# Expert phase: the overflow path moves into the third quad's gate stream, with its PSUM banks and the deferred combine adjusted

A Trainium2 kernel in Tile, reviewed for correctness before it was run.

## The reference

~~~python
import jax, jax.numpy as jnp
from jax import lax
import numpy as np
D_MODEL = 1024
BATCH = 1
SEQ = 256
DEPTH = 2
GRID_W = 64
CTX_LEN = 256
D_MIX = D_MODEL
POOL_WINDOWS = (2, 4, 8, 16)
POOL_GROUPS = len(POOL_WINDOWS)
POOL_WIDTH = D_MIX // 4
POOL_GC = POOL_WIDTH // POOL_GROUPS
HEAD_DIM = 64
N_HEADS = (D_MIX // 2) // HEAD_DIM
N_KV_HEADS = 2
GQA_GROUP = N_HEADS // N_KV_HEADS
ATTN_WIDTH = N_HEADS * HEAD_DIM
KV_WIDTH = N_KV_HEADS * HEAD_DIM
WINDOW = 128
BLOCK = 128
ROPE_BASE = 10000.0
FOUR_WIDTH = D_MIX - POOL_WIDTH - ATTN_WIDTH
FOUR_GROUPS = 4
FOUR_GC = FOUR_WIDTH // FOUR_GROUPS
POOL_OFF = 0
Q_OFF = POOL_OFF + POOL_WIDTH
K_OFF = Q_OFF + ATTN_WIDTH
V_OFF = K_OFF + KV_WIDTH
FOUR_OFF = V_OFF + KV_WIDTH
IN_WIDTH = FOUR_OFF + FOUR_WIDTH
N_EXPERT_GROUPS = 4
EXPERTS_PER_GROUP = 4
N_EXPERTS = N_EXPERT_GROUPS * EXPERTS_PER_GROUP
TOP_K_IN_GROUP = 2
D_EXPERT = D_MODEL // 2
EPS = 1e-6
NEG_INF = -1e30
kernel_name = "hybrid_pool_swa_fourier_hmoe_dit"
def rms_norm(x, g):
    xf = x.astype(jnp.float32)
    y = xf * lax.rsqrt(jnp.mean(xf * xf, axis=-1, keepdims=True) + EPS)
    return (y * g.astype(jnp.float32)).astype(x.dtype)
def axial_rope_tables(n_tokens, dtype):
    rows = n_tokens // GRID_W
    r = jnp.broadcast_to(jnp.arange(rows)[:, None], (rows, GRID_W)).reshape(-1).astype(jnp.float32)
    col = jnp.broadcast_to(jnp.arange(GRID_W)[None, :], (rows, GRID_W)).reshape(-1).astype(jnp.float32)
    half = HEAD_DIM // 2
    inv = 1.0 / (ROPE_BASE ** (jnp.arange(0, half, 2, dtype=jnp.float32) / half))
    ar = r[:, None] * inv
    ac = col[:, None] * inv
    ang = jnp.concatenate([ar, ar, ac, ac], axis=-1)
    return jnp.cos(ang).astype(dtype), jnp.sin(ang).astype(dtype)
def apply_axial_rope(x, cos, sin):
    a, b, c, d = jnp.split(x, 4, axis=-1)
    rot = jnp.concatenate([-b, a, -d, c], axis=-1)
    return x * cos[None, :, None, :] + rot * sin[None, :, None, :]
def pool_mixer(u, w, scale):
    B, N, _ = u.shape
    uf = u.astype(jnp.float32).reshape(B, N, POOL_GROUPS, POOL_GC)
    cs = jnp.concatenate([jnp.zeros_like(uf[:, :1]), jnp.cumsum(uf, axis=1)], axis=1)
    t = jnp.arange(N)
    outs = []
    for g, win in enumerate(POOL_WINDOWS):
        lo = jnp.clip(t - win // 2, 0, N - 1)
        hi = jnp.clip(t + win // 2 - 1, 0, N - 1)
        cnt = (hi - lo + 1).astype(jnp.float32)
        s = cs[:, hi + 1, g] - cs[:, lo, g]
        outs.append(s / cnt[None, :, None] - uf[:, :, g])
    y = jnp.stack(outs, axis=2).astype(u.dtype)
    y = jnp.einsum('bngc,gcd->bngd', y, w).reshape(B, N, POOL_WIDTH)
    return y * scale
def fourier_mixer(u, w):
    B, N, _ = u.shape
    uf = u.astype(jnp.float32).reshape(B, N, FOUR_GROUPS, FOUR_GC)
    y = jnp.fft.fftn(uf, axes=(1, 3), norm="ortho").real.astype(u.dtype)
    return jnp.einsum('bngc,gcd->bngd', y, w).reshape(B, N, FOUR_WIDTH)
def split_qkv(p, q_g, k_g):
    B, N, _ = p.shape
    q = rms_norm(p[..., Q_OFF:K_OFF].reshape(B, N, N_HEADS, HEAD_DIM), q_g)
    k = rms_norm(p[..., K_OFF:V_OFF].reshape(B, N, N_KV_HEADS, HEAD_DIM), k_g)
    v = p[..., V_OFF:FOUR_OFF].reshape(B, N, N_KV_HEADS, HEAD_DIM)
    return q, k, v
def latent_window_attention(q, k, v, kc, vc, sink):
    B, N = q.shape[:2]
    L = kc.shape[1]
    nb = N // BLOCK
    scale = HEAD_DIM ** -0.5
    qb = q.reshape(B, nb, BLOCK, N_KV_HEADS, GQA_GROUP, HEAD_DIM)
    def band(t):
        tp = jnp.pad(t, ((0, 0), (BLOCK, BLOCK), (0, 0), (0, 0))).reshape(B, nb + 2, BLOCK, N_KV_HEADS, HEAD_DIM)
        return jnp.concatenate([tp[:, :-2], tp[:, 1:-1], tp[:, 2:]], axis=2)
    kw, vw = band(k), band(v)
    s_loc = jnp.einsum('bnqhgd,bnkhd->bnhgqk', qb, kw).astype(jnp.float32) * scale
    qpos = jnp.arange(nb)[:, None, None] * BLOCK + jnp.arange(BLOCK)[None, :, None]
    kpos = (jnp.arange(nb)[:, None, None] - 1) * BLOCK + jnp.arange(3 * BLOCK)[None, None, :]
    valid = (jnp.abs(qpos - kpos) <= WINDOW) & (kpos >= 0) & (kpos < N)
    s_loc = jnp.where(valid[None, :, None, None], s_loc, NEG_INF)
    s_ctx = jnp.einsum('bnqhgd,blhd->bnhgql', qb, kc).astype(jnp.float32) * scale
    s_sink = jnp.broadcast_to(sink.astype(jnp.float32).reshape(1, 1, N_KV_HEADS, GQA_GROUP, 1, 1),
                              s_loc.shape[:-1] + (1,))
    p = jax.nn.softmax(jnp.concatenate([s_loc, s_ctx, s_sink], axis=-1), axis=-1).astype(v.dtype)
    o = (jnp.einsum('bnhgqk,bnkhd->bnqhgd', p[..., :3 * BLOCK], vw)
         + jnp.einsum('bnhgql,blhd->bnqhgd', p[..., 3 * BLOCK:3 * BLOCK + L], vc))
    return o.reshape(B, N, ATTN_WIDTH)
def context_attention(qc, kc, vc, sink):
    B, L = qc.shape[:2]
    scale = HEAD_DIM ** -0.5
    qg = qc.reshape(B, L, N_KV_HEADS, GQA_GROUP, HEAD_DIM)
    s = jnp.einsum('blhgd,bmhd->bhglm', qg, kc).astype(jnp.float32) * scale
    s_sink = jnp.broadcast_to(sink.astype(jnp.float32).reshape(1, N_KV_HEADS, GQA_GROUP, 1, 1), s.shape[:-1] + (1,))
    p = jax.nn.softmax(jnp.concatenate([s, s_sink], axis=-1), axis=-1)[..., :L].astype(vc.dtype)
    return jnp.einsum('bhglm,bmhd->blhgd', p, vc).reshape(B, L, ATTN_WIDTH)
def merge_heads(p, attn_out, pool_w, pool_scale, four_w, w_out):
    pool_out = pool_mixer(p[..., POOL_OFF:Q_OFF], pool_w, pool_scale)
    four_out = fourier_mixer(p[..., FOUR_OFF:IN_WIDTH], four_w)
    return jnp.concatenate([pool_out, attn_out, four_out], axis=-1) @ w_out
def hier_moe(h, w_grp, b_grp, w_rtr, b_rtr, w_gate, w_up, w_down):
    T = h.shape[0]
    p_grp = jax.nn.softmax((h @ w_grp + b_grp).astype(jnp.float32), axis=-1)
    pg, g = lax.top_k(p_grp, 1)
    logits_e = (h @ w_rtr + b_rtr).astype(jnp.float32).reshape(T, N_EXPERT_GROUPS, EXPERTS_PER_GROUP)
    logits_sel = jnp.einsum('tge,tg->te', logits_e, jax.nn.one_hot(g[:, 0], N_EXPERT_GROUPS, dtype=jnp.float32))
    pe, ie = lax.top_k(jax.nn.softmax(logits_sel, axis=-1), TOP_K_IN_GROUP)
    wts = pg * pe / jnp.sum(pe, axis=-1, keepdims=True)
    eid = g * EXPERTS_PER_GROUP + ie
    gates = jnp.sum(jax.nn.one_hot(eid, N_EXPERTS, dtype=jnp.float32) * wts[..., None], axis=1).astype(h.dtype)
    y = jnp.zeros_like(h)
    for e in range(N_EXPERTS):
        a = jax.nn.silu(h @ w_gate[e]) * (h @ w_up[e])
        y = y + gates[:, e:e + 1] * (a @ w_down[e])
    return y
def setup_inputs(seed: int = 0) -> dict:
    key = jax.random.key(seed)
    ks = jax.random.split(key, 24)
    f32 = jnp.float32
    D = D_MODEL
    nrm = lambda k, shape, s: jax.random.normal(k, shape, f32) * s
    return {
        "x": nrm(ks[0], (BATCH, SEQ, D), 1.0),
        "c": nrm(ks[1], (BATCH, D), 1.0),
        "ctx": nrm(ks[2], (BATCH, CTX_LEN, D), 1.0),
        "c_ctx": nrm(ks[3], (D,), 1.0),
        "w_mod": nrm(ks[4], (DEPTH, D, 6 * D), 0.5 * D ** -0.5),
        "b_mod": nrm(ks[5], (DEPTH, 6 * D), 0.02),
        "norm1_g": 1.0 + nrm(ks[6], (DEPTH, D), 0.05),
        "w_in": nrm(ks[7], (DEPTH, D, IN_WIDTH), D ** -0.5),
        "q_norm_g": 1.0 + nrm(ks[8], (DEPTH, HEAD_DIM), 0.05),
        "k_norm_g": 1.0 + nrm(ks[9], (DEPTH, HEAD_DIM), 0.05),
        "attn_sink": nrm(ks[10], (DEPTH, N_HEADS), 0.5),
        "pool_w": nrm(ks[11], (DEPTH, POOL_GROUPS, POOL_GC, POOL_GC), POOL_GC ** -0.5),
        "pool_scale": 1.0 + nrm(ks[12], (DEPTH, POOL_WIDTH), 0.05),
        "four_w": nrm(ks[13], (DEPTH, FOUR_GROUPS, FOUR_GC, FOUR_GC), FOUR_GC ** -0.5),
        "w_out": nrm(ks[14], (DEPTH, D_MIX, D), D_MIX ** -0.5),
        "norm2_g": 1.0 + nrm(ks[15], (DEPTH, D), 0.05),
        "w_grp": nrm(ks[16], (DEPTH, D, N_EXPERT_GROUPS), D ** -0.5),
        "b_grp": nrm(ks[17], (DEPTH, N_EXPERT_GROUPS), 0.01),
        "w_rtr": nrm(ks[18], (DEPTH, D, N_EXPERTS), D ** -0.5),
        "b_rtr": nrm(ks[19], (DEPTH, N_EXPERTS), 0.01),
        "w_gate": nrm(ks[20], (DEPTH, N_EXPERTS, D, D_EXPERT), D ** -0.5),
        "w_up": nrm(ks[21], (DEPTH, N_EXPERTS, D, D_EXPERT), D ** -0.5),
        "w_down": nrm(ks[22], (DEPTH, N_EXPERTS, D_EXPERT, D), D_EXPERT ** -0.5),
    }
def reference(x, c, ctx, c_ctx, w_mod, b_mod, norm1_g, w_in, q_norm_g, k_norm_g, attn_sink,
              pool_w, pool_scale, four_w, w_out, norm2_g, w_grp, b_grp, w_rtr, b_rtr,
              w_gate, w_up, w_down):
    B, N, D = x.shape
    L = ctx.shape[1]
    cos, sin = axial_rope_tables(N, x.dtype)
    s_lat = jax.nn.silu(c)
    s_ctx = jax.nn.silu(c_ctx)
    xc = ctx
    for l in range(DEPTH):
        last = l == DEPTH - 1
        mod = s_lat @ w_mod[l] + b_mod[l]
        sh1, sc1, g1, sh2, sc2, g2 = jnp.split(mod[:, None, :], 6, axis=-1)
        modc = s_ctx @ w_mod[l] + b_mod[l]
        ch1, cs1, cg1, ch2, cs2, cg2 = jnp.split(modc, 6)
        hc = rms_norm(xc, norm1_g[l]) * (1.0 + cs1) + ch1
        if last:
            pkv = hc @ w_in[l][:, K_OFF:FOUR_OFF]
            kc = rms_norm(pkv[..., :KV_WIDTH].reshape(B, L, N_KV_HEADS, HEAD_DIM), k_norm_g[l])
            vc = pkv[..., KV_WIDTH:].reshape(B, L, N_KV_HEADS, HEAD_DIM)
        else:
            pc = hc @ w_in[l]
            qc, kc, vc = split_qkv(pc, q_norm_g[l], k_norm_g[l])
            yc = merge_heads(pc, context_attention(qc, kc, vc, attn_sink[l]),
                             pool_w[l], pool_scale[l], four_w[l], w_out[l])
            xc = xc + cg1 * yc
        h = rms_norm(x, norm1_g[l]) * (1.0 + sc1) + sh1
        p = h @ w_in[l]
        q, k, v = split_qkv(p, q_norm_g[l], k_norm_g[l])
        q = apply_axial_rope(q, cos, sin)
        k = apply_axial_rope(k, cos, sin)
        y = merge_heads(p, latent_window_attention(q, k, v, kc, vc, attn_sink[l]),
                        pool_w[l], pool_scale[l], four_w[l], w_out[l])
        x = x + g1 * y
        h2 = (rms_norm(x, norm2_g[l]) * (1.0 + sc2) + sh2).reshape(B * N, D)
        moe_args = (w_grp[l], b_grp[l], w_rtr[l], b_rtr[l], w_gate[l], w_up[l], w_down[l])
        if last:
            x = x + g2 * hier_moe(h2, *moe_args).reshape(B, N, D)
        else:
            h2c = (rms_norm(xc, norm2_g[l]) * (1.0 + cs2) + ch2).reshape(B * L, D)
            out = hier_moe(jnp.concatenate([h2, h2c], axis=0), *moe_args)
            x = x + g2 * out[:B * N].reshape(B, N, D)
            xc = xc + cg2 * out[B * N:].reshape(B, L, D)
    return x
_drawn_inputs = setup_inputs
def setup_inputs(seed=0):
    import zlib
    import numpy as np
    out = dict(_drawn_inputs(seed))
    spreads = {}
    factors = {'norm1_g': 3.666,
     'q_norm_g': 8.0,
     'k_norm_g': 8.0,
     'attn_sink': 8.0,
     'pool_scale': 4.346,
     'b_grp': 64.0,
     'b_rtr': 36.299,
     'norm2_g': 3.112}
    for name, (base, spread) in spreads.items():
        noise = np.random.default_rng([zlib.crc32(name.encode()), seed]).standard_normal(out[name].shape)
        drawn = base * np.exp(spread * noise) if base else spread * noise
        out[name] = __import__('jax').numpy.asarray(drawn.astype(out[name].dtype))
    for name, factor in factors.items():
        out[name] = (out[name] * factor).astype(out[name].dtype)
    return out
~~~

## The kernel before

This version passed the check below.

Parts that the change does not touch are left out, as marked.

~~~python
import itertools
import math
from contextlib import ExitStack
import numpy as np
import concourse.bacc as bacc
import concourse.bass as bass
import concourse.tile as tile
from concourse import mybir
from concourse.bass_utils import run_bass_kernel_spmd
F32 = mybir.dt.float32
F32R = mybir.dt.float32r
I32 = mybir.dt.int32
BF16 = mybir.dt.bfloat16
AF = mybir.ActivationFunctionType
ALU = mybir.AluOpType
AX = mybir.AxisListType
PSUM = bass.MemoryType.PSUM
P = 128
L = 2
D = 1024
KD = 8
N = 256
T = 512
DE = 512
EPS = 1e-6
NH = 8
SCALE = 0.125
BIGNEG = -8e30
HH = 0
EO = 1, 0, 2
A0, NG, TW = 1, 1, 8
HW = 0
EXTRA = 1
CAP = {0: 96, 1: 64}
YD = 3 * 384
PAR_BMOD, PAR_NG, PAR_WR, PAR_BR, PAR_PSC = 0, 96, 128, 448, 488
PAR_W = 492
CO_ID, CO_ONE, CO_TOK, CO_SLOT, CO_BEFORE, CO_BASE, CO_QUAD, CO_FIRST, CO_ROW = 0, 128, 256, 768, 788, 804, 836, 840, 844
CO_W = 876
MC_ROT, MC_MASK = 0, 512
MC_W = 768
MB_POOL, MB_DFT, MB_CB, MB_PW, MB_FW = 0, 1088, 1600, 1856, 2112
BAND = 136
ML_G, ML_SINK = 0, 128
ML_W = 136
def build(tc, ctx, a, cap=CAP):
    nc = tc.nc
    V, S, G, PE = nc.vector, nc.scalar, nc.gpsimd, nc.tensor
    cst = ctx.enter_context(tc.tile_pool(name="cst", bufs=1))
    ring = ctx.enter_context(tc.tile_pool(name="ring", bufs=5))
    ps = ctx.enter_context(tc.tile_pool(name="ps", bufs=2, space=PSUM))
    dram = ctx.enter_context(tc.tile_pool(name="dram", bufs=1, space=bass.MemoryType.DRAM))
    shd = dram.tile([1, 2 * D], F32, name="shd")
    h2d = dram.tile([T, D], F32, name="h2d")
    gd = dram.tile([T, 4], F32, name="gd")
    yd = dram.tile([YD + 1, D], F32, name="yd")
    def phase(name, side="left"):
        return tc.tile_pool(name=name, bufs=1, side=side, reuse_waits="tile")
    def acc():
        return ps.tile([P, 512], F32, tag="acc", name="acc", bufs=4)
    def aux():
        return ps.tile([P, 512], F32, tag="aux", name="aux", bufs=2)
    def tmp():
        return ps.tile([P, 512], F32, tag="tmp", name="tmp", bufs=2)
# ... lines 65 to 73 left out
    def load(src, pieces=1, axis=-1, pool=None, pinned=False):
        pool = pool or ring
        t = pool.tile([P, 4096], F32, tag="w", name="w")
# ... lines 77 to 94 left out
    def load_split_parts(src, pinned=False, pool=None, pieces=1):
        w = load(src, pieces, 1, pool=pool, pinned=pinned)
        a_, b_ = w.shape[1], w.shape[2]
        parts = [ring.tile([P, 4096], F32R, tag="w", name="w" + x)[:, :a_ * b_].rearrange("p (a b) -> p a b", a=a_)
# ... lines 99 to 110 left out
    c2 = cst.tile([P, KD, 32], F32, name="c2")
    nc.sync.dma_start(c2, a["c2"])
    par = cst.tile([P, PAR_W], F32, name="par")
    co = cst.tile([P, CO_W], F32, name="co")
    xin = ExitStack()
    X = [p.tile([P, KD, N], F32, name=x) for p, x in ((cst, "xl"), (xin.enter_context(phase("xin")), "xc"))]
# ... lines 117 to 125 left out
    count = cst.tile([P, 256], BF16, name="count")
    V.tensor_scalar(count[:, 0:P], tokid[:, 0:P], slotid[1][:, 0:1], None, op0=ALU.is_gt)
    V.memset(count[:, P:2 * P], 1.0)
    chosen = cst.tile([P, 4, 16], BF16, name="chosen")
    eps = cst.tile([P, 1], F32, name="eps")
    V.memset(eps, EPS)
    warm = cst.tile([P, 1], F32, name="warm")
    sc2 = c2
    S.activation(sc2, c2, AF.Silu)
    modT = [cst.tile([P, 48, 2], F32, name=f"modT{l}") for l in range(L)]
    s1 = [[cst.tile([P, KD, 2], F32, name=f"s{l}{i}") for i in range(2)] for l in range(L)]
    def transpose(out, in_):
        PE.transpose(out, in_, ident)
    def keep_warm(n, bank=tmp):
        t = bank() if n else None
        for _ in range(n):
            tc.keep_in_program_order(PE.matmul(t[:, 0:256], count[:, 0:P], count, start=True, stop=True))
    def mod_stretch(l, st, pool, pinned=(), given=(), loaded=()):
# ... lines 144 to 159 left out
        if given:
            m = tmp()
            yield from products(range(len(given)), m)
            part = pool.tile([P, 512], F32, tag="ob", name="mp", bufs=1)
# ... lines 164 to 167 left out
        if in_rows:
            ms = pool.tile([P, 512], F32, tag="ob", name="ms", bufs=1)
# ... lines 170 to 178 left out
        else:
            ms = pool.tile([P, 512], F32, tag="ob", name="ms", bufs=1)
# ... lines 181 to 200 left out
    class Squares:
        def __init__(self, nt, pool, ps, tag="s512", bufs=4, ptag="pT"):
            self.nt, self.n, self.pool = nt, nt * P, pool
            self.tag, self.bufs = tag, bufs
            self.part = pool.tile([P, T], F32, tag=ptag, name="part", bufs=2)
            self.st = ps()
        def add(self, k, pinned=False):
            n, pool, p = self.n, self.pool, self.part
            sq = self.sq = pool.tile([P, T], F32, tag=self.tag, name="sq", bufs=self.bufs) if k else p
# ... lines 210 to 224 left out
        def rstd(self):
            self.column(self.sq, False)
            rs = cst.tile([P, 4], F32, tag="rs", name="rs", bufs=2)
# ... lines 228 to 230 left out
    def spread(out, x, pool, tag, bufs):
        m = x.shape[1]
        dg = pool.tile([P, m * P], F32, tag=tag, name="dg", bufs=bufs)
# ... lines 234 to 237 left out
    def norm_split(l, keep, put, rb):
        sh = modT[l][:, 0:8, :]
        for k in range(KD):
            t = keep.tile([P, T], F32, tag="s512", name="hx", bufs=4)
# ... lines 242 to 263 left out
    def mixers(l, keep, pool, rb, w01, mods, box):
# ... lines 265 to 267 left out
        ml = pool.tile([P, ML_W], F32, name="ml")
        mc = pool.tile([P, MC_W], F32, name="mc")
        rot = mc[:, MC_ROT:MC_ROT + 512].rearrange("p (t i c) -> p t i c", t=2, i=2)
        hp = keep if l == 0 else pool
        h = [hp.tile([P, KD, n], F32R, tag="h" + x, name="h" + x, bufs=1) for x in "hl"]
        if l == 0:
            hc = [x[:, :, N:] for x in h]
        else:
            hc = early[0].tile([P, 4096], F32R, tag="w", name="hc", bufs=1)
# ... lines 277 to 281 left out
        nsink = pool.tile([P, 8], F32, name="nsink")
# ... lines 283 to 286 left out
        for half in range(2):
            for kk in range(4):
                k = half * 4 + kk
                next(hgen)
                for tt in range(4):
# ... lines 292 to 294 left out
                    product(ka[tt // 2][:, (tt % 2) * 256:(tt % 2) * 256 + 256], lhs, [x[:, kk, 512:768] for x in w],
                            k == 0 and tt % 2 == 0, k == KD - 1)
                if half == 0:
                    nw = next(w1)
            w = nw
        if l:
            xin.close()
            early.append(ctx.enter_context(phase("early2")))
        pt = pool.tile([P, npt], F32, tag="pt", name="pt", bufs=1)
        if nt == 4:
# ... lines 305 to 311 left out
        vt = pool.tile([P, 4, P], F32, name="vt")
# ... lines 313 to 318 left out
        if l == 0:
            kT = slot0[0].tile([P, 4, T], F32R, tag="x", name="kT")
            qT = slot0[0].tile([P, 4096], F32R, tag="w", name="qT").rearrange("p (h t) -> p h t", h=NH)
        else:
            t = early[0].tile([P, 4096], F32R, tag="w", name="qkT", bufs=1)
            kT = t[:, 0:4 * T].rearrange("p (i t) -> p i t", i=4)
            qT = t[:, 4 * T:].rearrange("p (h t) -> p h t", h=NH)
        def heads(tt):
            lo = 0 if tt < nt else 8
            nh = 10 - lo
            sq = pool.tile([P, 640], F32, tag="s640", name="sqk", bufs=2)
# ... lines 330 to 332 left out
            ss = pool.tile([P, 10], F32, tag="ss", name="ss", bufs=2)
            V.tensor_reduce(ss[:, :nh], sq[:, :nh * 64].rearrange("p (h c) -> p h c", c=64), axis=AX.X, op=ALU.add)
            S.activation(ss[:, :nh], ss[:, :nh], AF.Sqrt, bias=eps, scale=1.0 / 64)
            rq = pool.tile([P, 10], F32, tag="rq", name="rq", bufs=2)
# ... lines 337 to 339 left out
            t1, t2 = [pool.tile([P, 640], F32, tag="s640", name=x, bufs=2) for x in ("t1", "t2")]
# ... lines 341 to 358 left out
            ks = pool.tile([P, 2, 2, 2, 64], F32R, tag="ks", name="ks", bufs=1)
# ... lines 360 to 364 left out
            for i in range(2 if tt < nt else 0):
                x = keep.tile([P, 512], F32R, tag="s512", name="qs", bufs=4)
                qs.append(x)
                xv = x.rearrange("p (c y) -> p c y", c=2)
                qv = t1[:, i * 256:(i + 1) * 256].rearrange("p (c y) -> p c y", c=2)
# ... lines 370 to 385 left out
        pf = (keep if l else pool).tile([P, nt, 512], F32, tag="xt" if l else "pf", name="pf", bufs=1 + l)
# ... lines 387 to 390 left out
        for t in range(2):
            for i, g in enumerate((gq, gk)):
# ... lines 393 to 395 left out
                for x in range(2):
                    V.tensor_tensor(sv[:, :, x, :], sv[:, :, x, :], gv[:, :, 1 - x, :], op=ALU.mult)
        fa = [acc() for _ in range(nt)]
        order = {3: 0, 5: 1, 7: 2, 8: 3} if l == 0 else {3: 2, 5: 3, 6: 0, 8: 1}
        tiles_ = list(order.values())
# ... lines 401 to 414 left out
        mix = [hp.tile([P, KD, n], F32R, tag="h" + x, name="m" + x, bufs=1) for x in "hl"]
        late = pool.tile([P, npt], F32, tag="pt", name="late", bufs=1)
        def scores(tt, c):
            k0 = 0 if tt < 2 else 2
            m = (4 - k0) * P
            if tt < 2:
                sp = [acc(), acc()]
                pr = [keep.tile([P, 512], F32, tag="s512", name="pr", bufs=4) for _ in range(2)]
            else:
                sp, pr = [x.rearrange("p (e t) -> p e t", e=2)
                          for x in (acc(), keep.tile([P, 512], F32, tag="s512", name="pr", bufs=4))]
# ... lines 426 to 431 left out
            t = pool.tile([P, 8], F32, tag="soft", name="soft", bufs=4)
# ... lines 433 to 454 left out
        def turned(tt, c, pr):
            out = []
            for e in range(2):
                if e == 0 or tt < 2:
                    t = tmp()
                    pT = keep.tile([P, 512], F32, tag="pT", name="pT", bufs=2)
                    at = 0
                for m in range(pr[e].shape[1] // P):
                    transpose(t[:, at:at + P], pr[e][:, m * P:(m + 1) * P])
                    out.append(pT[:, at:at + P])
                    at += P
                if e or tt < 2:
                    (V.tensor_copy if tt > 1 and c % 2 else S.copy)(pT, t)
            return out
        def attend():
            todo = [(tt, c) for tt in range(nt) for c in range(4)]
            live = {}
            def start(i):
                while len(live) < i and len(live) < len(todo):
                    x = todo[len(live)]
                    live[x] = scores(*x)
                    yield
            yield from start(2)
            for i, (tt, c) in enumerate(todo):
                k0 = 0 if tt < 2 else 2
                nk = 4 - k0
                if c == 0:
                    o = aux()
                pTs = turned(tt, c, live[tt, c])
                yield
# ... lines 485 to 497 left out
        def pooling():
            mb = load(a["mb"][l], pool=early[1] if l else None)
            box.append(mb)
            zT = [late[:, c * n:(c + 1) * n] for c in range(2)]
            at = mb[:, MB_POOL:MB_POOL + 8 * BAND].rearrange("p (t g c) -> p t g c", t=2, g=4)
            for s in range(nt // 2):
                z = aux()
                for c in range(2):
                    for t2 in range(2):
# ... lines 507 to 513 left out
            for c in range(2):
                y = aux()
                PE.matmul(y[:, :n], mb[:, MB_PW + c * P:MB_PW + (c + 1) * P], zT[c][:, :n], start=True, stop=True)
                psc = par[:, PAR_PSC + l * 2 + c:PAR_PSC + l * 2 + c + 1]
# ... lines 518 to 521 left out
        def fourier():
            mb = box.pop()
            mbd = late[:, 4 * n:4 * n + 512].rearrange("p (w c o) -> p w c o", w=2, c=2)
            G.memset(mbd, 0.0)
            mp = aux()
            for w_ in range(2):
                for c in range(2):
# ... lines 529 to 535 left out
            for c in range(2):
                gT = late[:, 2 * n:4 * n].rearrange("p (w t) -> p w t", w=2)
                for s in range(nt // 2):
                    g = aux()
                    for odd in range(2):
                        PE.matmul(g[:, odd * 256:(odd + 1) * 256], pf[:, 2 * s + odd, 256 + c * P:256 + (c + 1) * P],
# ... lines 542 to 545 left out
                yield
                y = aux()
                for w_ in range(2):
                    PE.matmul(y[:, :n], mbd[:, w_, c, :], gT[:, w_, :n], start=(w_ == 0), stop=(w_ == 1))
                split(mix[0][:, 6 + c, :n], mix[1][:, 6 + c, :n], y[:, :n])
                yield
        def project(half):
            w = load_split(a["w_out"][l, half], early[2] if l and half == HH else None)
            if l == 0 and half == HW:
                ahead.append(load(a["wg"][0, 0, 0], pool=slot0[0], pinned=True))
            if l and half == 0:
                ahead.extend(load(a["wg"][l, 0, i], pool=early[j], pinned=True) for i, j in enumerate(EO))
            for d in range(KD):
                y = aux() if half == 0 else acc()
                for i, mk in enumerate(((0, 1, 6, 7), (2, 3, 4, 5))[half]):
                    if half and i == 2:
                        yield None
                    product(y[:, :n], [x[:, i, d * P:(d + 1) * P] for x in w], [x[:, mk, :n] for x in mix],
# ... lines 564 to 569 left out
        room = pool.tile([P, npt], F32, tag="pt", name="room", bufs=1)
        if l == 0:
            G.dma_start(room[:, 0:2 * D], shd[0:1, :].to_broadcast([P, 2 * D]))
        box.append(room)
        yield from project(1)
    class Router:
        def __init__(self, l, nt, keep, pool, room):
# ... lines 577 to 581 left out
            t = pool.tile([P, 640], F32, tag="s640", name="ws", bufs=2)[:, 0:512]
            self.work = pool.tile([P, 640], F32, tag="s640", name="rw", bufs=2)
# ... lines 584 to 593 left out
            self.cst = keep.tile([P, 2, 20], F32, name="cst")
# ... lines 595 to 600 left out
            self.xt = [p.tile([P, nt, 512], F32, tag=tag, name="xt", bufs=1 + l) for p, tag in
# ... lines 602 to 604 left out
        def scaled(self, k):
            xs = self.keep.tile([P, T], F32, tag="s512", name="xs", bufs=4)
# ... lines 607 to 613 left out
        def products(self, k, xs):
# ... lines 615 to 618 left out
            if k == KD - 1:
# ... lines 620 to 622 left out
                PE.transpose(self.lp[:, P:P + m], t, ident[0:m, 0:m])
            t = acc()
            for tt in range(self.nt):
                transpose(t[:, tt * P:(tt + 1) * P], xs[:, tt * P:(tt + 1) * P])
# ... lines 627 to 630 left out
        def chunks(self, done, filler):
# ... lines 632 to 641 left out
            self.products(*last)
        def h2(self, tt, i, rs, eng):
            x = self.xt[i][:, tt, :]
            sh = self.sh[:, tt // 2, i * 512:(i + 1) * 512]
# ... lines 646 to 651 left out
    class Route:
        def __init__(self, l, nt, small, rt):
            self.l, self.nt, self.rt = l, nt, rt
            self.small, self.used = small.tile([P, 130 * nt], F32, name="small"), 0
            self.vec = small.tile([P, 4, nt], F32, name="vec")
            self.gov = small.tile([P, nt, 16], F32, name="gov")
            self.flag = small.tile([P, 1], I32, name="flag")
            self.rows = small.tile([P, 2 * nt], I32, name="rows") if l == 0 else None
            self.plan = small.tile([P, 8], I32, name="plan")
# ... lines 661 to 669 left out
        def choose(self, rs):
# ... lines 671 to 695 left out
            pin(V.tensor_scalar(m2, both, 1.5, None, op0=ALU.is_le))
            rk = acc()
            self.base = co[:, CO_BASE + self.l * 16:CO_BASE + (self.l + 1) * 16]
            if self.l == 0:
# ... lines 700 to 713 left out
        def arrange(self, ct):
# ... lines 715 to 725 left out
            V_ = pinned(V)
# ... lines 727 to 750 left out
        def slots(self, rk):
            l, nt = self.l, self.nt
            V_ = pinned(V)
# ... lines 754 to 785 left out
        def gates(self):
            nt, new, over = self.nt, self.new, self.over
            V_ = pinned(V)
# ... lines 789 to 821 left out
        def beyond(self):
            nt, new = self.nt, self.new
            M = self.M.rearrange("p (i t) c -> p i t c", i=2)
# ... lines 825 to 828 left out
            V.tensor_tensor(self.M, self.M, self.over(self.vec[:, 2:4, :].rearrange("p i t -> p (i t)"), 16), op=ALU.mult)
            V.tensor_tensor(self.gov, M[:, 0], M[:, 1], op=ALU.add)
            t = tmp()
            PE.matmul(t[:, 0:1], ones, anyv, start=True, stop=True)
# ... lines 833 to 835 left out
    def wd(l, q, i):
        f, n = (4, 256) if l and q == 3 else (2, 512)
        return a["wd"][l, q, i].rearrange("p (f e n) -> p f e n", f=f, e=4)
    def overflow(l, nt, h2, gov, fv, pool):
        nst = 3 if l == 0 else 2
        with tc.If(fv > 0):
            for tt in range(nt):
                if l == 0:
                    hm = pool.tile([P, nst * 512], F32, tag="oh", name="hm", bufs=2 - l)[:, :D]
                    G.dma_start(hm, h2d[tt * P:(tt + 1) * P, 0:D])
                else:
                    hm = h2[0][:, tt, :]
                hx = pool.tile([P, nst * 512], F32, tag="ol", name="hx", bufs=2 - l)[:, :D].rearrange("p (k t) -> p k t", k=KD)
                for i in range(2):
# ... lines 850 to 853 left out
                    if l == 0:
                        V.tensor_copy(hx[:, i * 4:i * 4 + 4, :], t)
                    else:
                        V.tensor_tensor(hx[:, i * 4:i * 4 + 4, :], t, modT[l][:, 24 + i * 4:28 + i * 4, 0:1]
                                        .to_broadcast([P, 4, P]), op=ALU.add)
                for e in range(16):
                    q, j = divmod(e, 4)
                    up = []
                    for src in (a["wg"], a["wu"]):
                        g = acc()
                        for ch in range(4):
                            w = pool.tile([P, nst, DE], F32, tag="oh", name="ow", bufs=2 - l)[:, 0:2]
                            G.dma_start(w, src[l, q, ch][:, :, j, :])
                            for kk in range(2):
                                k = ch * 2 + kk
                                PE.matmul(g, hx[:, k, :], w[:, kk, :], start=(k == 0), stop=(k == KD - 1))
                        up.append(g)
                    av = pool.tile([P, DE], F32, tag="sg", name="oa", bufs=3 - l)
                    S.activation(av, up[0], AF.Silu)
# ... lines 873 to 876 left out
                    at = pool.tile([P, 4, P], F32, tag="sg", name="oat", bufs=3 - l)
                    V.tensor_copy(at, t.rearrange("p (f t) -> p f t", f=4))
                    for hf in range(2):
                        y = acc()
                        for c in range(2):
                            w = pool.tile([P, nst * DE], F32, tag="oh", name="ow", bufs=2 - l)[:, 0:1024]
# ... lines 883 to 890 left out
                        ya = pool.tile([P, 512], F32, tag="sg", name="ya", bufs=3 - l)
                        V.tensor_scalar(ya, y, gov[:, tt, e:e + 1], None, op0=ALU.mult)
                        t = tmp()
                        for c in range(4):
# ... lines 895 to 900 left out
    def one_hots(nt, W, names, vec, pool, tags, width, bufs, dt, eng=V):
        OH = []
        for tt in range(nt):
            t = pool.tile([P, width], F32, tag=tags[0], name="sj", bufs=2)[:, :W]
            o = pool.tile([P, width], dt, tag=tags[1], name="OH", bufs=bufs)[:, :W]
            eng.tensor_scalar(t, names[:, :W], vec[:, 0, tt:tt + 1], None, op0=ALU.is_equal)
            eng.scalar_tensor_tensor(o, names[:, :W], vec[:, 1, tt:tt + 1], t, op0=ALU.is_equal, op1=ALU.add)
            OH.append(o)
        return OH
    def shift2(l):
        return [modT[l][:, 24 + k, 0:1] for k in range(KD)] if l else None
    def gather(nt, c0, c1, OH, h2, XT, banks, sh=None):
        W = c1 - c0
        m = min(4, len(banks))
        for k0 in range(0, KD, m):
            ks = range(k0, k0 + m)
            ys = [banks[k % len(banks)]() for k in ks]
            for i, x in enumerate(h2):
                for tt in range(nt):
                    for k, y in zip(ks, ys):
                        PE.matmul(y[:, :W], x[:, tt, k * P:(k + 1) * P], OH[tt][:, c0:c1], start=(i == 0 and tt == 0),
                                  stop=(x is h2[-1] and tt == nt - 1))
            for k, y in zip(ks, ys):
                if not sh:
# ... lines 925 to 929 left out
    def experts(l, nt, h2, vec, gov, fv, place, more, places, XT, xpool, pool, where, last):
        n = nt * P
        nst = 3 if l == 0 else 2
        W = nst * P
        def weights(src, pieces=1):
            return load(src, pieces, pool=next(where))
        def columns(c0):
            t = next(where).tile([P, 4096], F32, tag="w", name="w").rearrange("p (f e n) -> p f e n", f=4, e=4)
# ... lines 938 to 942 left out
        def slots(q, look=l == 0):
            SS = pool.tile([P, nst, n], F32R, tag="SS", name="SS", bufs=2)
            xg = []
            for st in range(nst):
                s_ = sid(q, st)
                t = pool.tile([P, n], F32, tag="sj", name="sj", bufs=2)
                V.tensor_scalar(t, bc[0], s_, None, op0=ALU.is_equal)
                V.scalar_tensor_tensor(SS[:, st, :], bc[1], s_, t, op0=ALU.is_equal, op1=ALU.add)
                if look:
                    xg.append(fetch(SS[:, st, :].bitcast(F32), q > 1))
            return SS, xg
        def fetch(ss, with_gates):
            ix = pool.tile([P, 1], F32, tag="ix", name="ix", bufs=2)
            t = pool.tile([P, n], F32, tag="sj", name="sk", bufs=2)
            V.scalar_tensor_tensor(t, ss, 1.0, tokid[:, :n], op0=ALU.mult, op1=ALU.mult, accum_out=ix)
            ii = pool.tile([P, 1], I32, tag="ii", name="ii", bufs=3)
            V.tensor_scalar(ii, ix, -1.0, 0.0, op0=ALU.add, op1=ALU.max)
            xg = pool.tile([P, D], F32, tag="xg", name="xg", bufs=3)
            gx = pool.tile([P, 4], F32, tag="gv", name="gv", bufs=3) if with_gates else None
# ... lines 962 to 978 left out
        def gates_fetched(q, xg):
            gt = pool.tile([P, nst], F32, tag="gt", name="gt", bufs=2)
            for st in range(nst):
                t = pool.tile([P, 2], F32, tag="gx", name="gx", bufs=2)
# ... lines 983 to 987 left out
        def gates(q):
            gt = pool.tile([P, nst], F32, tag="gt", name="gt", bufs=2)
            for st in range(nst):
                t = pool.tile([P, nst * 512], F32, tag="ol", name="sk", bufs=2 - l)[:, :2 * n]
# ... lines 992 to 998 left out
        def tiles(steps, last_k, out, hold=False):
# ... lines 1000 to 1002 left out
            for k, lhs, w in steps:
                go([(out[j // 2][j % 2 * 64:j % 2 * 64 + 64, :], lhs[:, j * 64:(j + 1) * 64], w[:, j, :])
                    for j in range(4)], k)
                if nst == 3:
                    held.append(([(out[2][32 * j:32 * j + 32, :], lhs[:, 256 + 32 * j:256 + 32 * j + 32], w[:, j, :])
                                  for j in range(4)], k))
                yield
            if held and not hold:
                with beyond(quad[0]):
                    while held:
                        go(*held.pop(0))
        bc = pool.tile([P, 2, n], F32, name="bc")
        if l == 0:
            bg = pool.tile([P, nst * 512], F32, tag="oh", name="bg", bufs=2)[:, :2 * n].rearrange("p (v t) -> p v t", v=2)
        else:
            bg = pool.tile([P, 2, n], F32, name="bg")
        names, bc = bc, [bc[:, 0, :], bc[:, 1, :], bg[:, 0, :], bg[:, 1, :]]
        def rows(vs):
            for v in vs:
                bp = acc()
                spread(bp, vec[:, v, :], pool, "sj", 2)
                S.copy(bc[v], bp[:, :n])
        if l == 0:
            x8 = slot0[0].tile([P, 2048], F32, tag="x", name="x8")
            yg = itertools.cycle([x8[:, 1536:1792], x8[:, 1792:2048]])
            z = pool.tile([P, D], F32, tag="xg", name="z", bufs=3)
            G.memset(z[0:1, :], 0.0)
            G.dma_start(yd[YD:YD + 1, :], z[0:1, :])
        def collect(tts):
            for tt in tts:
                if tt in (1, 2):
                    g = [pool.tile([P, nst, 512], F32, tag=("oh", "ol")[tt - 1], name="yr", bufs=2)[:, 0:2, :]
                         .rearrange("p a b -> p (a b)") for _ in range(2)]
                else:
                    g = [pool.tile([P, D], F32, tag="xg", name="yr", bufs=3) for _ in range(2)]
# ... lines 1038 to 1041 left out
                for i in range(2):
# ... lines 1043 to 1045 left out
                    for c in range(4):
                        k = i * 4 + c
                        x = X[tt // 2][:, k, tt % 2 * P:tt % 2 * P + P]
                        V.scalar_tensor_tensor(x, t[:, c * P:(c + 1) * P], modT[l][:, 40 + k, tt // 2:tt // 2 + 1], x,
                                               op0=ALU.mult, op1=ALU.add)
        pending = []
        sq = []
        quad = [0]
        for q in range(4):
            quad[0] = q
            ga = [acc() for _ in range(nst)]
            if l == 0:
                gt = gates_fetched(q, xg) if q > 1 else gts[q] if q else None
            for ch in range(4):
                w = ahead.pop(0) if ahead else weights(a["wg"][l, place[q], ch])
                drain(tiles([(ch * 2 + kk, XT[:, ch * 2 + kk, :], w[:, kk]) for kk in range(2)], KD - 1, ga,
                            ch % 2 == 0))
                if ch == 0:
                    while pending:
                        pending.pop()()
                if ch == 0 and q == 0:
                    rows(range(2))
                    if l == 0:
                        nSS, xg = slots(1)
                if ch == 1 and q == 0:
                    rows(range(2, 4))
                    SS = None if l == 0 else slots(0, False)[0]
            sg = []
            for st in range(2):
                t = pool.tile([P, DE], F32, tag="sg", name="sg", bufs=3 - l)
                S.activation(t, ga[st], AF.Silu)
                sg.append(t)
            if l == 0 and 0 < q < 3:
                nSS, xg = slots(q + 1)
            ua = [acc() if i < nst - 2 else aux() for i in range(nst)]
            for ch in range(4):
                w = weights(a["wu"][l, place[q], ch])
                drain(tiles([(ch * 2 + kk, XT[:, ch * 2 + kk, :], w[:, kk]) for kk in range(2)], KD - 1, ua,
                            ch % 2 == 0))
                if l == 0 and q == 3 and ch > 1:
                    collect(range(2 * ch - 4, 2 * ch - 2))
            if l:
                gt = gates(q)
# ... lines 1089 to 1092 left out
            if q < 3:
                if l:
                    nSS, _ = slots(q + 1)
                XT = xpool.tile([P, KD, W], F32, tag="XT", name="XT", bufs=1)
                if l == 0:
                    turning = turn(xg, XT)
                else:
                    sv = pool.tile([P, 2, nt], F32, tag="sv", name="sv", bufs=2)
                    V.tensor_scalar(sv, vec[:, 0:2, :], float(-(q + 1) * W), None, op0=ALU.add)
                    gather(nt, 0, W, one_hots(nt, W, tokid, sv, pool, ("sj", "OH"), n, nt, F32), h2, XT, [tmp], shift2(l))
            aT = (x8[:, 0:4 * W].rearrange("p (f t) -> p f t", f=4) if l == 0
                  else pool.tile([P, 4, W], F32, tag="aT", name="aT", bufs=1))
# ... lines 1105 to 1112 left out
            if nst == 3:
                sg.append(pool.tile([P, DE], F32, tag="sg", name="sg", bufs=3 - l))
# ... lines 1115 to 1117 left out
            def down(da, f0, w, c0=0, c1=512):
                f1 = f0 + w.shape[1]
                steps = tiles([(f, aT[:, f, :], w[:, f - f0]) for f in range(f0, f1)], 3, [d[:, c0:c1] for d in da], f1 < 4)
                for _ in steps:
                    if len(sg) == 3:
                        sg.append(None)
                        with beyond(q):
                            turned(2)
                    next(turning, None)
            def halves(da, c0=0, c1=512, parts=None):
                if parts is None:
                    parts = [pool.tile([P, nst, 512], F32R, tag=x, name=x, bufs=2 - l) for x in ("oh", "ol")]
# ... lines 1130 to 1139 left out
            def store(da, hf):
                ys = pool.tile([P, nst, 512], F32, tag=("oh", "ol")[hf], name="ys", bufs=2)
# ... lines 1142 to 1150 left out
                with there.Else():
                    put(2, ys[:, 0, :])
            def combine(hf, parts, k0=0, k1=4, bank=acc, q=q, SS=SS):
                for kk in range(k0, k1, 2):
                    kks = range(kk, min(kk + 2, k1))
                    ys = [(bank if kk % 4 else tmp)() for _ in kks]
                    def go(st, start=False, stop=False):
                        for y, c in zip(ys, kks):
                            for i, o in enumerate(parts):
                                PE.matmul(y[:, :n], o[:, st, c * P:(c + 1) * P], SS[:, st, :], start=start and i == 0,
                                          stop=stop and i == 1, skip_group_check=True)
                    go(0, start=True)
                    if nst == 3:
# ... lines 1164 to 1168 left out
            def add(k, y, q):
                for s in range(nt // 2):
                    x = X[s][:, k, :]
                    g = modT[l][:, 40 + k, s:s + 1]
                    if (k + s) % 3 == 2 and (q < 3 or k < 6):
                        t = next(yg) if l == 0 else pool.tile([P, N], F32, tag="yg", name="yg", bufs=2)
                        S.activation(t, y[:, s * N:(s + 1) * N], AF.Copy, scale=g)
                        G.tensor_tensor(x, x, t, op=ALU.add)
                    else:
                        V.scalar_tensor_tensor(x, y[:, s * N:(s + 1) * N], g, x, op0=ALU.mult, op1=ALU.add)
                if not last and q == 3:
                    if k == 0:
                        tc.keep_in_program_order(S.activation(warm, eps, AF.Sqrt))
                        sq.append(Squares(4, pool, acc, "xg", 3, "sj"))
                    sq[0].add(k)
                if last and q == 3:
                    nc.scalar.dma_start(a["out"][:, k, :], X[0][:, k, :])
            da = [[acc() if hf == 0 or i < nst - 2 else aux() for i in range(nst)] for hf in range(2)]
            if l == 0 and q < 3:
                for hf in range(2):
                    for c in range(2):
                        down(da[hf], 2 * c, weights(wd(l, place[q], 2 * hf + c)))
                    store(da[hf], hf)
            elif q < 3:
                p = []
                for hf in range(2):
                    for c in range(2):
                        down(da[hf], 2 * c, weights(wd(l, place[q], 2 * hf + c)))
                    if hf:
                        combine(0, p[0])
                    p.append(halves(da[hf]))
                if q == 1:
                    combine(1, p[1])
                else:
                    pending.append(lambda c=combine, p=p[1]: c(1, p, bank=aux))
            else:
                cuts = (0, 256, 512, 768, 896, 1024) if last else (0, 512, 768, 1024)
                parts = [None, None]
                ready = None
                for c0, c1 in itertools.pairwise(cuts):
                    hf = c0 // 512
                    m = c1 - c0
                    cols = c0 % 512, (c1 - 1) % 512 + 1
                    if m == 512:
                        for c in range(2):
                            down(da[hf], 2 * c, weights(wd(l, place[q], 2 * hf + c)))
                    else:
                        if l == 0:
                            w = columns(c0 % 512)
                        elif c0 % 256 == 0:
                            w = weights(wd(l, q, c0 // 256), 256 // m)
                        if not last and c1 == cuts[-1]:
                            w0 = load_split_parts(a["w_qkv"][l + 1, 0])
                        down(da[hf], 0, w[:, :, :, c0 % 256:c0 % 256 + m], *cols)
                    if ready:
                        combine(*ready)
                    parts[hf] = halves(da[hf], *cols, parts[hf])
                    ready = hf, parts[hf], cols[0] // P, cols[1] // P
                combine(*ready)
            if q < 3:
                SS = nSS
            if q == 1:
                overflow(l, nt, h2, gov, fv, pool)
        if last:
            return None
        rs = sq[0].rstd()
        return rs, (drain(w0), load_split_parts(a["w_qkv"][l + 1, 1], True))
    def spread_rb(rs, pool):
        rb = tmp()
        spread(rb, rs, pool, "s512", 4)
        return rb
    for l in range(L):
# ... lines 1241 to 1244 left out
        if l == 0:
            slot0.append(slot_stack.enter_context(phase("slot0", "right")))
        keep_stack = ExitStack()
        keep = keep_stack.enter_context(phase(f"mk{l}", "right"))
        if l == 0:
            with phase("start0", "right") as p0, phase("start1", "right") as p1:
                chunks = [load(a["w_mod"][0, 0, ch], pool=p) for ch, p in enumerate((p0, p1, None))]
                nc.sync.dma_start(par, a["par"])
                chunks.append(load(a["w_mod"][0, 0, 3], 2, 1))
                w0 = load_split_parts(a["w_qkv"][0, 0], pieces=4)
                sq = Squares(4, keep, tmp)
# ... lines 1256 to 1260 left out
        with phase(f"mix{l}", "right") as pool:
# ... lines 1262 to 1284 left out
            if l:
                keep_warm(12, acc)
            W = 384 if l == 0 else 256
            names = tokid
            if l == 0:
                names = pool.tile([P, 512], F32, tag="ob", name="names", bufs=1)[:, :W]
# ... lines 1291 to 1295 left out
            if l:
                keep_warm(24, acc)
            if l == 0:
                for tt in range(nt):
                    rt.h2(tt, 0, rs, G)
            ro.slots(rk)
            OH = one_hots(nt, W, names, ro.vec, keep, ("pT", "s512"), T, 4, F32 if l else F32R, pinned(V))
# ... lines 1303 to 1306 left out
            if l == 0:
                for tt in range(nt):
                    rt.h2(tt, 1, rs, V if tt == 3 else G)
                h2 = [keep.tile([P, nt, D], F32R, tag="h" + x, name="h2" + x, bufs=1) for x in "hl"]
                for i in range(2):
                    for tt in range(nt):
                        split(*[h[:, tt, i * 512:(i + 1) * 512] for h in h2], rt.xt[i][:, tt, :], G if i and tt < 2 else V)
                    nc.scalar.dma_start(h2d.rearrange("(t p) c -> p t c", p=P)[:, :, i * 512:(i + 1) * 512], rt.xt[i])
        if l == L - 1:
            spare = rp_stack.enter_context(tc.tile_pool(name="spare", bufs=EXTRA, reuse_waits="tile"))
        with phase(f"xt{l}") as hp:
            if l:
                h2 = [hp.tile([P, nt, D], F32, name="h2")]
                for i in range(2):
                    for tt in range(nt):
                        x, h = rt.xt[i][:, tt, :], h2[0][:, tt, i * 512:(i + 1) * 512]
                        if i:
                            tc.keep_in_program_order(V.tensor_scalar(h, x, rs[:, tt:tt + 1], None, op0=ALU.mult))
                        else:
                            S.activation(h, x, AF.Copy, scale=rs[:, tt:tt + 1])
            XT = hp.tile([P, KD, W], F32, tag="XT", name="XT", bufs=1)
            gather(nt, 0, 256, OH, h2, XT, [acc, acc, acc, acc, aux, tmp, tmp, acc], shift2(l))
            drain(filler)
            ro.gates()
# ... lines 1331 to 1335 left out
            if l == 0:
                with tc.If(more[0] > 0):
                    gather(nt, 256, W, OH, h2, XT, [acc])
            fv = ro.beyond()
            vec, gov = ro.vec, ro.gov
            keep_stack.close()
            with phase(f"ex{l}") as pool:
                where = itertools.cycle([ring] * 5 + ([spare] * EXTRA + early if l else slot0))
                nxt = experts(l, nt, None if l == 0 else h2, vec, gov, fv, place, more, ro.rows, XT, hp, pool, where, l == L - 1)
        rp_stack.close()
        slot_stack.close()
def constants():
# ... lines 1348 to 1357 left out
    co[:, CO_BASE:CO_BASE + 16] = np.tile(np.arange(4) * 96 + 1, 4)
# ... lines 1359 to 1397 left out
def kernel(x, c, ctx, c_ctx, w_mod, b_mod, norm1_g, w_in, q_norm_g, k_norm_g, attn_sink,
           pool_w, pool_scale, four_w, w_out, norm2_g, w_grp, b_grp, w_rtr, b_rtr,
           w_gate, w_up, w_down):
    A = lambda v: np.asarray(v)
    C = np.ascontiguousarray
# ... lines 1403 to 1411 left out
    wi = A(w_in).reshape(L, KD, P, 1280)
    pairs = lambda v, ax: v.reshape(v.shape[:ax] + (2, 4) + v.shape[ax + 1:]).swapaxes(ax, ax + 1).reshape(v.shape)
    wq = pairs(wi[..., 256:768].reshape(L, KD, P, NH, 64), 3).reshape(L, KD, P, 512)
    wo = A(w_out)
# ... lines 1416 to 1436 left out
    for l in range(L):
# ... lines 1438 to 1442 left out
        fw = A(four_w)[l].reshape(2, P, 64).transpose(1, 0, 2).reshape(P, 128)
        ml.append(np.concatenate([np.broadcast_to(g, (P, 128)),
                                  np.broadcast_to(pairs(A(attn_sink)[l], 0)[None], (P, 8))], 1))
        mb.append(np.concatenate([mb0, pw.reshape(P, 256), fw], 1))
    arrays["ml"], arrays["mb"] = C(np.stack(ml)), C(np.stack(mb))
    arrays["names"] = C(names)
    nc = bacc.Bacc("TRN2", target_bir_lowering=False, num_devices=1)
    aps = {k: nc.dram_tensor(k, v.shape, mybir.dt.from_np(v.dtype), kind="ExternalInput").ap()
           for k, v in arrays.items()}
    aps["out"] = nc.dram_tensor("out", (P, KD, N), F32, kind="ExternalOutput").ap()
# ... lines 1453 to 1458 left out
~~~

## The change

The rare overflow path, which runs every expert densely for tokens beyond an expert's capacity, moves from the end of the second quad to the middle of the third quad's gate products. In layer 1 the second half of quad 1's combine can then be deferred behind the next quad's first gate products, as quads 0 and 2 already do. Because the gate accumulators are live at the new place, the overflow's gate and up products take the two `aux` banks in place of two `acc` banks.

~~~diff
--- before.py
+++ after.py
@@ -859,9 +859,9 @@
                 for e in range(16):
                     q, j = divmod(e, 4)
                     up = []
                     for src in (a["wg"], a["wu"]):
-                        g = acc()
+                        g = aux()
                         for ch in range(4):
                             w = pool.tile([P, nst, DE], F32, tag="oh", name="ow", bufs=2 - l)[:, 0:2]
                             G.dma_start(w, src[l, q, ch][:, :, j, :])
                             for kk in range(2):
@@ -1062,8 +1062,10 @@
                             ch % 2 == 0))
                 if ch == 0:
                     while pending:
                         pending.pop()()
+                if ch == 1 and q == 2:
+                    overflow(l, nt, h2, gov, fv, pool)
                 if ch == 0 and q == 0:
                     rows(range(2))
                     if l == 0:
                         nSS, xg = slots(1)
@@ -1196,12 +1198,9 @@
                         down(da[hf], 2 * c, weights(wd(l, place[q], 2 * hf + c)))
                     if hf:
                         combine(0, p[0])
                     p.append(halves(da[hf]))
-                if q == 1:
-                    combine(1, p[1])
-                else:
-                    pending.append(lambda c=combine, p=p[1]: c(1, p, bank=aux))
+                pending.append(lambda c=combine, p=p[1]: c(1, p, bank=aux))
             else:
                 cuts = (0, 256, 512, 768, 896, 1024) if last else (0, 512, 768, 1024)
                 parts = [None, None]
                 ready = None
@@ -1226,10 +1225,8 @@
                     ready = hf, parts[hf], cols[0] // P, cols[1] // P
                 combine(*ready)
             if q < 3:
                 SS = nSS
-            if q == 1:
-                overflow(l, nt, h2, gov, fv, pool)
         if last:
             return None
         rs = sq[0].rstd()
         return rs, (drain(w0), load_split_parts(a["w_qkv"][l + 1, 1], True))
~~~

## The check

The check is the build for the chip, then a run in the instruction-level simulator with its race detector on. The run must end, and the outputs must be finite and agree with the reference within bounds. The ways it can end:

A. it passes
B. a data race: two accesses to the same memory (SBUF, PSUM or DRAM) that nothing orders, a PSUM bank conflict among them
C. a semaphore race: a wait that different increments can meet, or an increment or clear that is not ordered with a wait and can change what the wait sees
D. deadlock or hang: instructions wait on each other for ever, whether the build finds the cycle, the simulator stops, or the run times out
E. NaN or inf turns up in an output or on the way
F. wrong values: finite, but they differ from the reference by more than the check allows
G. a read of memory that was never written or still holds another tile's data, or an access out of bounds
H. the build refuses the kernel: no space, an operand or instruction that the hardware rules do not allow, or a check of the builder such as low-precision accumulation
I. the chip stops the program with an error

## The review, before the run

**PSUM `acc` (4 banks).** At the new call, `ga = [acc() for _ in range(nst)]` is live: 3 banks in layer 0, 2 in layer 1. `ga[2]` gets its first write under `beyond(quad[0])` at ch 1, which precedes the overflow in code order. One bank is left in layer 0. With `g = aux()`, the visible `acc` use in `overflow` is `y = acc()`, one at a time: `ya` reads it out before the next half's `y` is written. The old `g = acc()` pair would have needed two banks with one free, so that edit is required and was made. Any omitted transpose bank would also be needed only singly, since it is copied to `hx` or `at` before `y` starts.

**PSUM `aux` (2 banks).** `up` holds both, until the Silu and the omitted multiply read them. Earlier holders:
- Layer 0: `da[1][1]` and `da[1][2]` of quad 1, evacuated by `store`.
- Layer 1: `da[1]`, evacuated by `halves`, then the two `bank=aux` tiles of the pending combine, read by `add`.

All of these precede the overflow in the code. `ua` is allocated after the gate loop. There is no cycle.

**Open accumulation across the If.** `ga` starts at ch 0 and stops at ch 3, with the If between ch 1 and ch 2. The Trainium skill's PSUM page says a starting matmul clears written-bits only in its own bank and quadrants; overflow writes other banks. Layer 0 already leaves `ga[0]` and `ga[1]` open across the `beyond` If at ch 1. `held` is empty at the call, because ch 1 passes `hold=False`.

**Deferred combine, quad 1.** This branch is layer 1 only. `combine` binds `q=q, SS=SS` at definition, so it keeps quad 1's selection matrix. Tag `SS` has 2 slots, for quads 1 and 2. Quad 3's is requested only after quad 2's up products, by which time `pending.pop()()` has run at ch 0. The lambda binds `c` and `p` by default argument.

**SBUF `oh`/`ol`, one slot each in layer 1.** `p[1]` occupies both until the pending combine at ch 0. Overflow needs `ol` for `hx` and `oh` for `ow` at ch 1, so the order is right. Calling overflow before the pending combine would have deadlocked. `gates(q)` takes `ol` only after the up products. In layer 0 there are 2 slots each, and quad 1's `ys` tiles release after their DMAs.

**SBUF `sg`.** Quad 1's tiles are consumed into `aT`. Quad 2's are allocated after the gate loop. Overflow's `av`, `at`, `ya` fit 2 slots, as before: `av` is done after its transposes.

**Sums into X.** Overflow still comes after quad 1's deferred `add` and before quad 3's `collect` and `Squares`. The order of the additions into X does not change.

**Inputs.** `h2`, `h2d`, `gov` and `modT` are not rewritten in quads 1 or 2. Overflow indexes weights with its own static `q`, not with `place[q]`.

**Control flow.** The call is not nested in another If and separates no If from its Else. The register behind `fv` lives slightly longer, but quad 0 remains the peak, with every `more` and `place` value live there.

**Trip count.** `ch == 1 and q == 2` is met once per layer, and the old call is removed, so there is neither a double nor a missing addition. After quad 2 the pending list is emptied at quad 3's ch 0, as before.

**Least trusted place.** The single free `acc` bank in layer 0 inside the If, since some overflow lines are omitted. Only two such tiles live at once would block it, and the visible structure leaves no room for that.

Chances: A 0.87, B 0.02, C 0.01, D 0.05, E 0.005, F 0.02, G 0.01, H 0.01, I 0.005.

Forecast: A

## The result

The version deadlocked.

~~~text
DeadlockException: Deadlock detected!
Tile acc_3362 (needed by I-3302, BassTileConditionalBlock from kernel.py::841) is waiting for a slot of tag 'acc' (without tag= or offset=, a tile's tag is its name) of pool 'ps' (bufs=4); only 3 of that tag's slots are held (by acc_3255, acc_3256, acc_3257), but this control-flow block can't start until as many are free as its body uses.
Tile w_9008 (needed by I-9009, InstDMACopy from kernel.py::87) is waiting for a slot of tag 'w' (without tag= or offset=, a tile's tag is its name) of pool 'ring' (bufs=5); all of that tag's slots are held by w_8832, w_8842, w_8879, w_8931, w_8960.
If the tiles on a line above must be live at the same time, raise bufs= for their tag or give some of them another tag.
  line 1450, in kernel: with tile.TileContext(nc) as tc, ExitStack() as es:
~~~

## The repair

A later version passed the same check. Against the failing version:

~~~diff
--- before.py
+++ after.py
@@ -871,19 +871,19 @@
                     av = pool.tile([P, DE], F32, tag="sg", name="oa", bufs=3 - l)
                     S.activation(av, up[0], AF.Silu)
                     V.tensor_tensor(av, av, up[1], op=ALU.mult)
                     t = tmp()
                     for f in range(4):
                         transpose(t[:, f * P:(f + 1) * P], av[:, f * P:(f + 1) * P])
                     at = pool.tile([P, 4, P], F32, tag="sg", name="oat", bufs=3 - l)
                     V.tensor_copy(at, t.rearrange("p (f t) -> p f t", f=4))
                     for hf in range(2):
-                        y = acc()
+                        y = aux()
                         for c in range(2):
                             w = pool.tile([P, nst * DE], F32, tag="oh", name="ow", bufs=2 - l)[:, 0:1024]
                             src = wd(l, q, hf * 2 + c)
                             m, wide = src.shape[1], src.shape[3]
                             w = w.rearrange("p (f n) -> p f n", f=m)
                             G.dma_start(w, src[:, :, j, :])
                             for i in range(m):
                                 f, c0 = (c * 2 + i, 0) if m == 2 else (i, c * 256)
                                 PE.matmul(y[:, c0:c0 + wide], at[:, f, :], w[:, i, :], start=(f == 0),
~~~

## Why

The tool's first Tile line says that an If block cannot start. The block is `with tc.If(fv > 0):` in `overflow`. Counting back from the diff hunk that puts `for e in range(16):` at line 859, this If is line 841, the line the tool names.

**Holder, earlier in the code.** In quad 2, `ga = [acc() for _ in range(nst)]` creates the gate accumulators. The tool lists three holders, acc_3255 to acc_3257. Three `acc` tiles created in a row match `nst == 3`, which is layer 0. Their products run over all four `ch` trips. The first reader shown is `S.activation(t, ga[st], AF.Silu)`, after the `ch` loop.

**Waiter, later in the code.** The change puts `if ch == 1 and q == 2:` / `overflow(l, nt, h2, gov, fv, pool)` inside that loop, after the products of `ch` 1 and before those of `ch` 2. At this point `acc` has 4 − 3 = 1 free slot.

The change moved the gate and up banks of `overflow` to `aux`, but left `y = acc()` for the down product. That line runs for every `tt`, 16 experts and two halves. The tool states the rule: the block "can't start until as many are free as its body uses". One was free and the block still waited, so the body counts for at least two.

That count fits the code. The second half's down product needs `at`, its weights and a bank. It does not need `ya` of the first half, so two `y` tiles can be live together unless a lack of slots prevents it.

The If therefore waits for slots of `ga`. `ga` is freed only after the products of `ch` 2 and 3 and the Silu, which are coded after the If. Since the build reports a deadlock with `ga` still held, the scheduler did not bring them all forward. The cycle is closed.

**The second Tile line of the message** looks like a consequence. w_9008 waits on `ring`, whose five slots are held by w_8832 to w_8960. If tile numbers follow creation order, as w_9008 beside I-9009 suggests, these weights come after acc_3362, a tile of the If's body. They would be weights fetched ahead for products behind the blocked If.

At the old place, the end of quad 1, `store` or `halves` and `combine` had already read out the accumulators. All of `acc` could come free without passing the If, so taking `g` and `y` from `acc` did no harm.

**The repair** is one line, `y = acc()` to `y = aux()`. Every visible bank of the body is then `aux` or `tmp`. In layer 0 the `aux` tiles of quad 1 are read out by `store` earlier, and `ua` is created after the `ch` loop. The If no longer needs anything that `ga` holds. This is a cure of the slot cycle, not a silenced check. Inside the body, `up` is read into `av` before `y` is written, so two `aux` banks suffice. No other line of the repair's hunk differs.

The parts of the change about `pending` have no role in the reported wait. They lie in the layer 1 branch, and the three holders point to layer 0.

The evidence does not settle how the builder reckons a body's need, whether as the peak of its schedule or otherwise. Nor does it settle what kept the Silu behind the If, or whether layer 1, with two of four slots held, would also have stuck.

## On a chip

The fault would do no harm on a chip, because the exception comes at the `tile.TileContext` line during the build and no program is produced. This rests on the tool message; nothing shown tells whether a schedule confined to the one free bank would have run correctly.

## The review in hindsight

The review went to the right place, counted one free `acc` bank in layer 0 and even named it as least trusted, then closed it wrongly. The failing step is "one at a time: `ya` reads it out before the next half's `y` is written." No line shown makes the second depend on the first. The second half's matmuls read `at` and `w`, not `ya`, so nothing shown except a shortage of slots forces `y` to one bank.

The review also assumed that a block which could make do with one bank will be started with one. An If is scheduled as a discrete unit, so the whole body's need for a tag has to be met at its entry. By its own count, `ga` held three of four banks and, in code order, was released only after the If. With `y = acc()` allocated anew in each half of each expert, that should have kept the suspicion open and raised D well above 0.05.

Its reading of `oh`, `ol`, `SS` and the deferred combine is not contradicted by the runs.

## What to carry to other kernels

When an If block is moved into the middle of an open accumulation, list every tag its body allocates and subtract the slots held by tiles whose last use lies after the block. The build wants free at entry as many slots as the body uses for tiles that hold none yet, so the fewest slots it could live on is not the number to count. Where too few are left, look for a tag with enough free slots at the new place, and check every allocation of the contended tag in the body, not only those that are obviously live together.
